# A change to a kernel

A Trainium2 kernel in raw Bass. Each change is traced through the code before it is run; then its result is given, and at the end why.

## The inputs

From the reference program:

~~~python
D_MODEL = 1024
BATCH = 1
SEQ = 256
DEPTH = 1
N_HEADS = 8
QK_NOPE_DIM = 64
QK_ROPE_DIM = 32
V_HEAD_DIM = 64
Q_LORA_RANK = 256
KV_LORA_RANK = 128
ATTN_WIDTH = N_HEADS * V_HEAD_DIM
CONV_WIDTH = 512
CONV_K = 3
N_BRANCH = 2
BRANCH_WIDTH = 512
D_FF = 2816
N_SUB = 3
ROPE_THETA = 10000.0
Q_BLOCK = 128
EPS = 1e-6
IN_COLS = Q_LORA_RANK + KV_LORA_RANK + QK_ROPE_DIM + 3 * CONV_WIDTH + N_BRANCH * D_MODEL
GRID_W = 64
HEAD_DIM_A = 128
N_Q_HEADS_A = 8
N_KV_HEADS_A = 2
HEAD_DIM_B = 64
N_HEADS_PER_DIL = 4
DIL_PAIRS = ((128, 1), (512, 4), (2048, 16))
N_HEADS_B = N_HEADS_PER_DIL * len(DIL_PAIRS)
BAND_BLOCK = 64
N_REL_BUCKETS = 32
REL_MAX_DIST = 1024
D_FF_2 = 4 * D_MODEL
D_PLE = 256
NORM_EPS = 1e-6
NEG_INF = -1e30
SPLIT_SIZES = (
    N_Q_HEADS_A * HEAD_DIM_A,
    N_KV_HEADS_A * HEAD_DIM_A,
    N_KV_HEADS_A * HEAD_DIM_A,
    N_HEADS_B * HEAD_DIM_B,
    N_HEADS_B * HEAD_DIM_B,
    N_HEADS_B * HEAD_DIM_B,
    D_MODEL,
    D_MODEL,
)
def setup_inputs(seed=0):
    out = dict(first_inputs(seed))
    for name, value in second_inputs(seed + 1).items():
        if name != "x":
            out[name + "_2"] = value
    return out
def setup_inputs(seed=0):
    import zlib
    import numpy as np
    out = dict(_drawn_inputs(seed))
    spreads = {}
    factors = {'b_ada': 2.871,
     'q_a_norm': 8.0,
     'kv_a_norm': 8.0,
     'q_norm_nope': 8.0,
     'k_norm_nope': 8.0,
     'q_norm_rope': 8.0,
     'k_norm_rope': 8.0,
     'norm_mix_g_2': 7.644,
     'b_gate_2': 21.684,
     'q_norm_g_2': 8.0,
     'k_norm_g_2': 8.0,
     'norm_ple_g_2': 200.0,
     'norm_mlp_g_2': 5.835,
     'p_2': 3.428,
     'w_ple_gate_2': 4.888,
     'w_ple_2': 3.437}
    for name, (base, spread) in spreads.items():
        noise = np.random.default_rng([zlib.crc32(name.encode()), seed]).standard_normal(out[name].shape)
        drawn = base * np.exp(spread * noise) if base else spread * noise
        out[name] = __import__('jax').numpy.asarray(drawn.astype(out[name].dtype))
    for name, factor in factors.items():
        out[name] = (out[name] * factor).astype(out[name].dtype)
    return out
~~~

## The kernel

This version passes the check below. Parts that the changes do not touch are left out, as marked.

~~~python
from contextlib import ExitStack
import numpy as np
import concourse.bass as bass
from concourse import mybir
from concourse.alu_op_type import AluOpType as ALU
F32, F32R, I32, BF16 = mybir.dt.float32, mybir.dt.float32r, mybir.dt.int32, mybir.dt.bfloat16
FN = mybir.ActivationFunctionType
AXIS = mybir.AxisListType
NR, NS = 4, 4
U = 2048
D, T, NF, NH1 = 1024, 256, 8, 22
EPS = 1e-6
# ... lines 13 to 23 left out
def unit_list():
# ... lines 25 to 30 left out
    def ada(*ids):
        return ("ada", [("ada", i, 0, 1024) for i in ids])
    def ada_pairs(first, n):
        return [ada(first + i, first + i + 1) for i in range(0, n, 2)]
# ... lines 35 to 48 left out
    for k in range(8):
        out.append(ada(8 + k, k))
# ... lines 51 to 84 left out
            ("conv_out", 2), ("gates", 1), ("gates", 2), ("gates", 0), ("gates", 3), ("gates", 4), ("gates", 5),
            ("gates", 6), ("gates", 7)]
ADA_1 = [1, 3, 4, 5, 8, 10, 11, 13, 13, 15, 17, 17, 19, 19, 21, 23]
ADA_2 = [0, 4, 4, 4, 13, 14, 15, 19]
# ... lines 89 to 95 stand in the diff
HEADS_AT, KEYS_AT, ATTENTION_AT = (37, 53), 75, 70
TURN_K, TURN_Q, TURN_B = (20, 10), (13, 7), (3, 10)
COLS = [("b_ada", 72), ("norm_w", 24), ("q_a", 2), ("kv_a", 1), ("wq", 1), ("wk", 1), ("conv", 12), ("b_gate", 16),
        ("mix_g", 8), ("mlp_g", 8), ("ple_g", 8)]
ROWS = [("q_rope", 32), ("k_rope", 32), ("q_g", 128), ("k_g", 128), ("fin_g", 1024)]
CONS = [("ident", 128), ("ones", 128), ("invn", 4), ("invh", 48), ("invf", 16)]
# ... lines 102 to 105 left out
    out, at = {}, 0
# ... lines 107 to 121 left out
class Issued:
    def __init__(self, ins):
        self.ins = ins
    def then_inc(self, signal, n):
        if self.ins is not None:
            self.ins.then_inc(signal.sem, n)
class Engine:
    def __init__(self, e):
        self.e, self.passed = e, {}
    def wait_ge(self, signal, value):
        if self.passed.get(signal.name, 0) < value:
            self.passed[signal.name] = value
            if self.e is not None:
                self.e.wait_ge(signal.sem, value)
    def activation(self, o, i, func=FN.Copy, **kw):
        return Issued(self.e and self.e.activation(o, i, func, **kw))
    def tensor_tensor(self, *a):
        return Issued(self.e and self.e.tensor_tensor(*a))
    def tensor_scalar(self, *a, **kw):
        return Issued(self.e and self.e.tensor_scalar(*a, **kw))
# ... lines 142 to 149 left out
    def memset(self, *a):
        return Issued(self.e and self.e.memset(*a))
    def reciprocal(self, *a):
        return Issued(self.e and self.e.reciprocal(*a))
    def matmul(self, o, w, m, start, stop):
        return Issued(self.e and self.e.matmul(o, w, m, start=start, stop=stop, skip_group_check=True))
# ... lines 156 to 161 left out
        self.ap, self.before = ap, before
# ... lines 163 to 172 left out
class Ring:
    def __init__(self, bufs):
        self.bufs, self.i = bufs, 0
    def take(self):
# ... lines 177 to 181 left out
        raise AssertionError("every piece is held")
class Memory:
    def __init__(self, nc, ctx, wts, xt, c_in, pos, cols_in, rows_in, cons_in, cons2_in, relb, pT, scratch, out):
# ... lines 185 to 192 left out
        self.x = sb("x", [128, NF, T])
        self.h = sb("h", [128, 2, NF, T + 2], F32R)
# ... lines 195 to 198 left out
        self.csil = sb("csil", [128, 1024])[:, :]
        self.junk = sb("junk", [128, 1024], BF16)[:, :]
        self.con = sb("con", [128, NCON])
# ... lines 202 to 207 left out
        self.acc = sb("acc", [128, T])[:, :]
        self.rbc = sb("rbc", [128, T])[:, :]
# ... lines 210 to 227 left out
        self.ident, self.ones = self.kc("ident"), self.kc("ones")
# ... lines 229 to 238 left out
    def kc(self, name):
        a, b = OK[name]
        return self.con[:, a:b]
# ... lines 242 to 244 left out
    def reg(self, kb, n, dt=None):
        assert kb * 256 + n <= RK * 256
        key = (kb, n, dt)
        if key not in self.regs:
            name = f"R{kb}_{n}" + ("" if dt is None else "r")
            self.regs[key] = self.nc.alloc_sbuf_tensor_at(name, [128, n], dt or F32, offset=self.R0 + kb * 1024)
        return self.regs[key][:, :]
# ... lines 252 to 258 left out
    def hk2(self, k):
        return self.h[:, 0, k, :], self.h[:, 1, k, :]
    def half(self, w, p):
        n = self.widths[self.wunits[w]]
# ... lines 263 to 268 stand in the diff
        return self.reg(36 + 3 * t, 768).rearrange("p (h d) -> p h d", h=8)
    def qrs(self):
        return self.reg(56, 512)
    def v1(self, t):
# ... lines 273 to 317 left out
    def up(self, name, *events, by=1):
        s = self.m.sema(name)
        s.n += by
        for ev in events:
            self.m.events[ev] = (name, s.n)
        self.own = s, s.n
        return s, by
    def at(self, *event):
        if event not in self.m.events:
            assert self.e.e is None, event
            return self.m.sema("early"), 0
        name, n = self.m.events[event]
        return self.m.sema(name), n
# ... lines 331 to 336 left out
class Plan:
    def __init__(self, m):
        self.m, self.steps = m, []
        self.loads, self.taken, self.w, self.cur, self.used, self.lead = 0, 0, 0, None, 0, 0
        self.pend, self.split, self.hold = [], set(), False
        self.apart, self.late = False, set()
# ... lines 343 to 350 left out
    def add(self, name, *args):
        self.steps.append((name, args))
# ... lines 353 to 356 left out
    def take_unit(self):
        i = self.taken
        self.taken += 1
        kind, blocks = self.m.units[i]
        if kind == "ada":
            self.pend += [("ada", i, b, n) for b, (_, n, _, _) in enumerate(blocks)]
        else:
            w = self.m.windex[i]
            self.add("hi", i, w, (0,) if self.apart else (0, 1))
            if self.apart:
                self.late.add(w)
            self.pend += [("lo", i, w, p) for p in range(2)]
    def fill(self, n=1):
        for _ in range(0 if self.hold else n):
            self.piece()
    def piece(self):
        if self.pend:
            name, i, *a = self.pend.pop(0)
            if name == "lo" and a[0] in self.late:
                self.late.remove(a[0])
                self.add("hi", i, a[0], (1,))
            self.add(name, i, *a)
            if name == "lo":
                self.split.add(tuple(a))
            if not self.pend or self.pend[0][1] != i:
                self.load()
    def flush(self):
        while self.pend:
            self.piece()
    def need(self, n):
        m = self.m
        if self.cur is None:
            last = m.wunits[min(self.w + self.lead, len(m.wunits) - 1)]
            while self.taken <= last:
                while len(self.pend) > (AHEAD if self.lead else 0):
                    self.piece()
                self.take_unit()
# ... lines 394 to 396 left out
        for part in range(self.used * 2 // width, -(-(self.used + n) * 2 // width)):
            while (self.cur, part) not in self.split:
                self.piece()
    def went(self, n):
# ... lines 401 to 403 left out
        before = self.tiles
        self.tiles += n // 128
        if self.lead and self.tiles // PACE > before // PACE and len(self.pend) > KEEP and not self.hold:
            self.piece()
# ... lines 408 to 426 left out
    def square(self, st, f, permuted=False):
        b = self.m.tq.take() if f else None
        self.add("square", st, f, b, permuted)
        if f == 0:
            return
        if f < NF - 1:
            self.fill()
            self.add("sum_squares", st, f, b)
            done(b, ("acc", st, f))
        else:
            self.last_square = b
    def token_factor(self, st, on_pool=False):
        bank = self.m.banks[7].take()
# ... lines 440 to 444 left out
    def x_norm(self, st, on_pool=False):
        bank = self.token_factor(st, on_pool)
        if st == "f1":
# ... lines 448 to 454 left out
    def norm_rows(self, norm, func=FN.Copy):
        st, bank, diag = norm
# ... lines 457 to 459 left out
        self.add("rbc", st, bank, func)
        done(bank, ("rbc", st))
    def hx(self, st, f, permuted=False):
        self.add("hx_hi", st, f, permuted)
        self.fill()
        self.add("hx_lo", st, f, permuted)
    def glu_evac(self, st, bank, j):
        s, q = self.m.tq.take(), self.m.tq.take()
        self.add("silu", st, j, bank, s)
        self.fill()
# ... lines 470 to 473 left out
        self.fill()
        self.add("hid_lo", st, j, q)
        done(q, ("hid", st, j))
    def glu2(self, st, bk, j, between=None):
# ... lines 478 to 484 left out
    def glu_evac2(self, st, banks, j):
# ... lines 486 to 492 left out
        self.fill()
# ... lines 494 to 497 left out
        self.fill()
# ... lines 499 to 509 left out
    def residual(self, st, f, bank, nst, permuted=False, shift=None):
# ... lines 511 to 514 left out
        self.square(nst, f, permuted)
# ... lines 516 to 519 left out
    def first_ffn(self):
        m = self.m
        B, tq = m.banks, m.tq
        self.add("zeros")
        self.add("load_x")
# ... lines 525 to 530 stand in the diff
            self.add("spread_c", i, cb[i])
# ... lines 532 to 563 stand in the diff
                self.lead = 1
            for j in range(8):
                for i in range(2):
                    self.mm(128, "up", "f1", j, k, i, bk[j])
                if k == 7:
                    if j in TAKE_AFTER:
                        self.take_unit()
                    self.glu_evac("f1", bk[j], j)
        self.lead = NS - 1
        ring = Ring(B[0:7])
        for j in range(8, NH1):
            bank = ring.take()
            for k in range(8):
                for i in range(2):
                    self.mm(128, "up", "f1", j, k, i, bank)
            self.glu_evac("f1", bank, j)
# ... lines 580 to 585 left out
        self.add("exp_ready")
        self.add("gcol", 0, 0.5)
        self.add("acol", 1, range(8))
        for f, bank in self.down("f1", ring, NH1, "down"):
            self.residual("f1", f, bank, "m1", shift=1)
    def mixer_1(self):
# ... lines 592 to 621 left out
        for i in range(3):
# ... lines 623 to 626 left out
            self.add("c_hi", i, cbuf[i // 2])
            if i == 1:
                self.add("c_squares", sqs[0])
            self.fill()
            self.add("c_lo", i, cbuf[i // 2])
        self.add("kr_shifted", cbuf[1], zbs[3])
        done(zbs[3], ("kr_shifted",))
        done(cbuf[0], ("c_lo", 1))
        def c_sums():
# ... lines 636 to 639 left out
            done(cbuf[1], ("c_sums",), ("c_lo", 2))
# ... lines 641 to 647 left out
        def conv_in(i, between):
# ... lines 649 to 658 left out
            self.fill()
            self.add("conv_u", i, xs, zc, y)
            self.add("conv_tap", i, y)
            self.fill()
# ... lines 663 to 666 left out
        def conv_out(i, between):
# ... lines 668 to 670 left out
            for n in range(2):
# ... lines 672 to 677 left out
                self.fill()
# ... lines 679 to 797 left out
        self.apart = False
# ... lines 799 to 813 left out
        for f, bank in self.down("m1", bk, 8, "down_1"):
# ... lines 815 to 840 left out
        for f, bank in self.down("f2", bk, NH1, "down"):
# ... lines 842 to 1004 left out
        for f, bank in self.down("m2", bk, 8, "down_2"):
# ... lines 1006 to 1138 left out
class Sync(Program):
    def run(self):
        steps = {"load_c": self.load_c, "load_con": self.load_con, "load": self.load,
# ... lines 1142 to 1150 left out
    def load_con(self):
        m, e = self.m, self.e
        e.dma_start(m.con[:, :], m.cons_in[:, :]).then_inc(*self.up("con_in", ("con",), by=16))
        e.dma_start(m.cols[:, :], m.cols_in[:, :]).then_inc(*self.up("cols_in", ("cols",), by=16))
    def load(self, i):
        m, e = self.m, self.e
        if i >= NR:
            kind, blocks = m.units[i - NR]
            if kind == "ada":
                e.wait_ge(*self.at("ada", blocks[-1][1]))
            else:
                e.wait_ge(*self.at("lo", m.windex[i - NR], 1))
# ... lines 1163 to 1170 left out
    def load_mask(self):
        m, e = self.m, self.e
        e.wait_ge(*self.at("x", "f1", 7))
# ... lines 1174 to 1228 left out
class Tensor(Program):
    def run(self):
        steps = {"spread_c": self.spread_c, "keep_busy": self.keep_busy, "token_sums": self.token_sums, "spread": self.spread, "up": self.up_tile,
# ... lines 1232 to 1241 left out
        for name, args in self.plan.steps:
            if name in steps:
                steps[name](*args)
    def weights(self, n):
# ... lines 1246 to 1250 left out
        for part in range(a * 2 // width, -(-(a + n) * 2 // width)):
            e.wait_ge(*self.at("lo", self.cur, part))
        return m.ring[:, s, 0, a:a + n], m.ring[:, s, 1, a:a + n]
    def went(self, ins, n, *events):
# ... lines 1255 to 1258 left out
        if events:
            ins.then_inc(*self.up("products", *events))
# ... lines 1261 to 1268 left out
    def wide_tile(self, o, x, start, stop, *events):
        e = self.e
        w = self.weights(128)
        e.matmul(o.rearrange("p (s n) -> p s n", s=2), w[0], x, start, stop)
# ... lines 1273 to 1282 stand in the diff
        z = m.zeros()
        for _ in range(IDLE[n]):
            e.matmul(m.banks[6].ap[:, 0:128], z, z, True, True)
    def token_sums(self, st, bank, sq):
# ... lines 1287 to 1297 stand in the diff
            e.matmul(b[:, 256 + 2 * i:258 + 2 * i], m.acc[:, 128 * i:128 * (i + 1)], m.ones[:, 0:2], i == 0, False)
        e.wait_ge(*self.at("square", st, 7))
        e.matmul(b[:, 256:258], sq.ap[:, 0:128], m.ones[:, 0:2], False, True)
        e.matmul(b[:, 258:260], sq.ap[:, 128:256], m.ones[:, 0:2], False, True).then_inc(
            *self.up("token_sums", ("sums", st)))
    def spread(self, st, i, bank, g):
        m, e = self.m, self.e
        e.wait_ge(*self.at("diagonal", st, i))
        e.matmul(bank.ap[:, 128 * i:128 * (i + 1)], m.ones, g.ap[:, 0:128], i == 0, True).then_inc(
# ... lines 1307 to 1355 left out
    def project(self, name, k, i, n, banks):
# ... lines 1357 to 1362 left out
        ins = self.product(banks[i].ap[0:n, 0:T + 2], w, self.m.hk2(k), k == 0, k == 7)
        self.went(ins, n, *([("project", name)] if k == 7 and i == len(banks) - 1 else []))
    def c_sums(self, b, sqs, cbuf):
# ... lines 1366 to 1368 left out
        for i in range(2):
            if i == 1:
                e.wait_ge(*self.at("c_square", 2))
            for t in range(2):
                e.matmul(b.ap[:, 4 * i + 2 * t:4 * i + 2 * t + 2], sqs[i].ap[:, 128 * t:128 * t + 128], m.ones[:, 0:2],
# ... lines 1374 to 1378 left out
    def queries(self, k, qn, qr):
# ... lines 1380 to 1382 left out
        e.wait_ge(*self.at("c_lo", k))
        for t in range(2):
# ... lines 1385 to 1388 left out
            ins = self.product(qr.ap[:, 256 * t:256 * t + 256], at, (w[0][:, 512:768], w[1][:, 512:768]),
                               k == 0 and t == 0, k == 1)
        self.went(ins, 768, *([("queries",)] if k == 1 else []))
    def keys(self, kn, v_b):
# ... lines 1393 to 1395 left out
        e.wait_ge(*self.at("c_lo", 2))
        for t in range(2):
# ... lines 1398 to 1400 left out
            ins = self.product(v_b[t].ap, at, (w[0][:, 512:1024], w[1][:, 512:1024]), True, True)
        self.went(ins, 1024, ("keys",))
    def turn_heads(self, src, hp, b):
        m, e = self.m, self.e
        self.turn(b)
        for i in range(2):
            for t in range(2):
# ... lines 1408 to 1414 left out
                ins = e.transpose(b.ap[0:96, c:c + 128], nat[:, 2 * hp + i, :], m.ident)
        ins.then_inc(*self.up("heads_turned", ("turn_heads", src, hp)))
# ... lines 1417 to 1432 left out
    def pv_1(self, hp, o, pts):
# ... lines 1434 to 1437 left out
        for part in range(2):
            for i, pt in enumerate(pts):
# ... lines 1440 to 1442 left out
                else:
                    ins = e.matmul(a[:, 128:256], m.v1(1)[:, 64 * h:64 * h + 64], pt.ap[:, 256:384], False, True)
        ins.then_inc(*self.up("pv1_ready", ("pv_1", hp)))
# ... lines 1446 to 1462 left out
    def natural(self, name, k, n, b):
# ... lines 1464 to 1468 left out
        for i in range(2):
            at = a[0][:, 128 * i:128 * (i + 1)], a[1][:, 128 * i:128 * (i + 1)]
            ins = self.product(b[i].ap[:, 0:n], at, w, k == 0, k == 7)
        self.went(ins, n, *([("natural", name)] if k == 7 else []))
    def turn_2(self, name, b, src):
# ... lines 1474 to 1481 left out
        for i in range(2 if name[0] == "kA" else 4):
            ins = e.transpose(b.ap[:, 128 * i:128 * i + 128], src.ap[:, 128 * i:128 * i + 128], m.ident)
        ins.then_inc(*self.up("qk_turned", ("turn_2", name)))
# ... lines 1485 to 1494 left out
    def turn_pa(self, n, b, p):
# ... lines 1496 to 1498 left out
        for i, c in enumerate((0, 2, 1, 3)):
            ins = e.transpose(b.ap[:, 128 * i:128 * i + 128], p.ap[:, 128 * c:128 * c + 128], m.ident)
        ins.then_inc(*self.up("pA_turned", ("turn_pA", n)))
# ... lines 1502 to 1510 left out
    def scores_b(self, n, *banks):
# ... lines 1512 to 1517 left out
        for g in range(3):
            i = 2 * g + a
            for side, b in enumerate(banks):
# ... lines 1521 to 1523 left out
                ins = e.matmul(o, m.QB()[rows, i, 128 * t:128 * t + 128], k, g == 0, True)
        ins.then_inc(*self.up("scoresB_ready", ("scores_B", n)))
    def turn_pb(self, n, b, p):
# ... lines 1527 to 1529 left out
        for i in range(4):
            ins = e.transpose(b.ap[:, 128 * i:128 * i + 128], p.ap[:, 128 * i:128 * i + 128], m.ident)
        ins.then_inc(*self.up("pB_turned", ("turn_pB", n)))
    def pv_b(self, n, o_bank, pts):
# ... lines 1534 to 1541 left out
        for i in range(4):
            v = m.vB(i if i < 2 else t)
            for side, pt in enumerate(pts):
                s = 2 * a + side + (0 if i < 2 else 4 * (i - 1))
                ins = e.matmul(o_bank.ap[64 * side:64 * side + 64, c:c + 128], v[:, 64 * s:64 * s + 64],
                               pt.ap[:, 128 * i:128 * i + 128], i == 0, i == 3)
        ins.then_inc(*self.up("pvB_ready", ("pv_B", n)))
# ... lines 1549 to 1572 left out
    def embed(self, c, k, banks):
# ... lines 1574 to 1578 left out
        for t in range(2):
            p = [a[:, T * k + 128 * t:T * k + 128 * t + 128] for a in m.p_pair()]
            ins = self.product(banks[t].ap, p, w, k == 0, k == 1)
        self.went(ins, 512, *([("embed", c)] if k == 1 else []))
    def embed_gate(self, k, banks):
# ... lines 1584 to 1588 left out
        for t in range(2):
            h = [a[:, 128 * t:128 * t + 128] for a in m.hk(k)]
            ins = self.product(banks[t].ap, h, w, k == 0, k == 7)
        self.went(ins, 512, *([("ple", 0), ("ple", 1)] if k == 7 else []))
    def last_gate(self, n, k, bank):
# ... lines 1594 to 1598 left out
        for part in range(2):
            e.wait_ge(*self.at("lo", w, part))
# ... lines 1601 to 1603 left out
        ins = self.product(bank.ap[:, a - 512:b - 512], h, ws, k == 0, k == 7)
        if k == 7:
            ins.then_inc(*self.up("products", ("ple", n)))
# ... lines 1607 to 1614 left out
X_OF = {"m1": "f1", "f2": "m1", "m2": "f2", "ml": "m2", "pl": ("ml", 1)}
NORM_BEFORE = {"m1": "f1", "f2": "m1", "m2": "f2", "ml": "m2"}
SUB = {"f1": 0, "m1": 1, "f2": 2}
def gain_of(m, st, f):
    if st in ("m1", "f2"):
        i = 8 * SUB[st] + f
        return m.acol[:, i:i + 1]
    return m.cc({"m2": "mix_g", "ml": "mlp_g", "pl": "ple_g"}[st], f)
def hx_tiles(m, st, f, permuted):
    src, (hi, lo) = m.x[:, f, :], m.hk(f)
    return (perm(src), classes(hi), classes(lo)) if permuted else (src, hi, lo)
# ... lines 1626 to 1632 stand in the diff
                 "conv_shift": self.conv_shift, "conv_tap": self.conv_tap, "conv_xs": self.conv_xs, "conv_gate_shift": self.conv_gate_shift,
                 "conv_hi": self.conv_hi, "gate_shift": self.gate_shift, "gate_tanh": self.gate_tanh,
                 "q_out": self.q_out, "qr_out": self.qr_out, "v_out": self.v_out, "k_out": self.k_out,
                 "head_squares": self.head_squares, "heads_kr": self.heads_kr, "turned_heads": self.turned_heads,
# ... lines 1637 to 1645 left out
        for name, args in self.plan.steps:
            if name in steps:
                steps[name](*args)
    def hi(self, i, w, parts):
# ... lines 1650 to 1653 left out
        for p in parts:
            a, b = m.half(w, p)
            e.activation(m.ring[:, w % NS, 0, a:b], m.raw[:, i % NR, a:b]).then_inc(
                *self.up("weights_hi", ("hi", w, p)))
    def load_x(self):
        m, e = self.m, self.e
        e.dma_start(m.x[:, 0:4, :], m.xt[:, 0:4, :]).then_inc(*self.up("x0_in", ("x_in", 0), by=16))
        e.dma_start(m.x[:, 4:8, :], m.xt[:, 4:8, :]).then_inc(*self.up("x1_in", ("x_in", 1), by=16))
    def silu_c(self):
        m, e = self.m, self.e
# ... lines 1664 to 1669 stand in the diff
        e.activation(m.csil[:, 512 * i:512 * i + 512], bank.ap).then_inc(*self.up("c_silu", ("csil", i)))
# ... lines 1671 to 1677 stand in the diff
        if f:
            self.turn(b)
        else:
            e.wait_ge(*self.at("sums", NORM_BEFORE[st]))
        o, x = b.ap if f else m.acc, m.x[:, f, :]
        if permuted:
            o, x = classes(o), perm(x)
        e.activation(o, x, FN.Square).then_inc(
            *self.up("squares", ("square", st, f), *([] if f else [("acc", st, 0)])))
    def rbc(self, st, bank, func):
        m, e = self.m, self.e
        e.wait_ge(*self.at("spread", st, 1))
        e.activation(m.rbc, bank.ap[:, 0:T], func).then_inc(*self.up("factors_ready", ("rbc", st)))
    def acol_0(self, k):
# ... lines 1692 to 1694 left out
        e.wait_ge(*self.at("ada", 8 + k))
        e.activation(m.acol[:, k:k + 1], m.mod[:, 8 + k:9 + k], FN.Identity, scale=w, bias=w).then_inc(
            *self.up("first_scales", ("acol", 0, k)))
    def h_hi(self, k):
        m, e = self.m, self.e
        e.wait_ge(*self.at("xr", k))
        e.wait_ge(*self.at("ada", k))
        e.activation(m.hk(k)[0], m.reg(44 + k, 256), FN.Identity, bias=m.mod[:, k:k + 1]).then_inc(
            *self.up("h_hi", ("h_hi", k)))
    def hx_hi(self, st, f, permuted):
        m, e = self.m, self.e
        src, hi, _ = hx_tiles(m, st, f, permuted)
        e.wait_ge(*self.at("x", X_OF[st], f))
        if st in ("m1", "f2"):
            e.wait_ge(*self.at("acol", SUB[st]))
        e.activation(hi, src, scale=gain_of(m, st, f)).then_inc(*self.up("h_hi", ("hx_hi", st, f)))
    def shift_hi(self, sub):
        m, e = self.m, self.e
        e.wait_ge(*self.at("ada", 24 * sub + 7))
        shift = m.mod[:, 24 * sub:24 * sub + 8].unsqueeze(2).to_broadcast([128, 8, 2])
        e.activation(m.h[:, 0, :, T:T + 2], shift).then_inc(*self.up("shift_hi", ("shift_hi", sub)))
    def silu(self, st, j, bank, s):
# ... lines 1717 to 1719 left out
        e.activation(s.ap, bank.ap[:, 0:T], FN.Silu).then_inc(*self.up("silu", ("silu", st, j)))
# ... lines 1721 to 1724 left out
    def rope_sin(self, b):
        e = self.e
        e.wait_ge(*self.at("rope_angles"))
        e.activation(b.ap[:, 96:128], b.ap[:, 64:96], FN.Sin).then_inc(*self.up("sines"))
        e.activation(b.ap[:, 128:160], b.ap[:, 64:96], FN.Sin, scale=0.5).then_inc(*self.up("sines", ("rope_sin",)))
# ... lines 1730 to 1735 left out
    def c_square(self, i, q, zb, sq):
        e = self.e
        if i != 1:
            self.turn(sq)
        e.wait_ge(*self.at("c_scaled", i))
        e.activation(sq.ap[:, T * (i % 2):T * (i % 2) + T], q.ap, FN.Square, bias=zb.ap[:, 0:1]).then_inc(
            *self.up("c_squares", ("c_square", i)))
    def c_hi(self, i, c):
        e = self.e
        e.wait_ge(*self.at("c_normed", i))
        e.activation(self.m.pair(16 + 2 * i)[0], c.ap[:, T * (i % 2):T * (i % 2) + T]).then_inc(
            *self.up("c_hi", ("c_hi", i)))
    def c_sums_out(self, b, kn):
# ... lines 1749 to 1753 left out
        for t in range(2):
            e.activation(kn.ap[:, 96 + 32 * t:128 + 32 * t], kn.ap[:, 8 + 32 * t:40 + 32 * t], FN.Square,
# ... lines 1756 to 1762 left out
    def conv_xs(self, i, xs, zx):
        e = self.e
        e.wait_ge(*self.at("conv_shift", i, 0))
        e.activation(xs.ap, xs.ap, FN.Identity, bias=zx.ap[:, 0:1]).then_inc(*self.up("conv_xs", ("conv_xs", i)))
# ... lines 1767 to 1781 left out
    def exp_ready(self):
        m, e = self.m, self.e
        e.wait_ge(*self.at("con"))
        e.activation(m.smx[0:1, 0, 7:8], m.ones[0:1, 0:1], FN.Exp).then_inc(*self.up("scalar_own"))
# ... lines 1786 to 1790 left out
    def gate_tanh(self, f, i, q, zb):
# ... lines 1792 to 1795 left out
        e.activation(m.gates1(f)[:, T * i:T * i + T], q.ap, FN.Tanh, scale=0.5, bias=zb.ap[:, 0:1]).then_inc(
# ... lines 1797 to 1814 left out
    def head_squares(self, n, t, b, on_act):
        e = self.e
        if on_act:
# ... lines 1818 to 1820 left out
            e.activation(by_head(b.ap[:, 0:8 * w]), src, FN.Square).then_inc(
# ... lines 1822 to 1859 left out
    def gate_silu(self, st, j, s, zb):
# ... lines 1861 to 1863 left out
        e.activation(s.ap, s.ap, FN.Silu, bias=zb.ap[:, 0:1]).then_inc(*self.up("silu", ("gate_silu", st, j)))
    def ka_square(self, t, b, s):
# ... lines 1866 to 1868 left out
        e.activation(s.ap[:, 0:256], b.ap[:, 0:256], FN.Square).then_inc(*self.up("head_squares", ("kA_square", t)))
# ... lines 1870 to 1873 left out
    def qa_square(self, g, t, b, s):
# ... lines 1875 to 1877 left out
        e.activation(s.ap, b.ap, FN.Square).then_inc(*self.up("head_squares", ("qA_square", g, t)))
# ... lines 1879 to 1914 left out
        at = 0
# ... lines 1916 to 1926 left out
    def exp_b(self, n, s, p):
# ... lines 1928 to 1930 left out
        e.activation(p.ap, s.ap, FN.Exp, scale=-1.0, bias=m[:, 2:3], accum_out=m[:, 4:5]).then_inc(
# ... lines 1932 to 1943 left out
    def gate2_tanh(self, f, q):
# ... lines 1945 to 1947 left out
        e.activation(q.ap, q.ap, FN.Tanh, scale=0.5, bias=m.bhalf[:, f:f + 1]).then_inc(
# ... lines 1949 to 1974 left out
    def x_square(self, t, h, b):
# ... lines 1976 to 1979 left out
        e.activation(m.junk[:, 512 * t:512 * t + 512], b.ap, FN.Square, accum_out=m.fst[:, t, h:h + 1]).then_inc(
            *self.up("squares", ("x_square", t, h)))
# ... lines 1982 to 1984 left out
    def ple_tanh(self, n, bank, q):
# ... lines 1986 to 1990 left out
        e.activation(q.ap[:, 0:b - a], bank.ap[:, a % 512:a % 512 + b - a], FN.Tanh, scale=m.fst[:, t, 6:7]).then_inc(
            *self.up("gate_tanh", ("ple_tanh", n)))
    def final_square(self, n):
# ... lines 1994 to 2001 left out
        e.activation(m.junk[:, j:j + b - a], m.xn(t)[:, a:b], FN.Square, accum_out=m.fst[:, t, c:c + 1]).then_inc(
            *self.up("squares", ("final_square", n)))
# ... lines 2004 to 2020 left out
class Elementwise(Program):
# ... lines 2022 to 2043 left out
    def diagonal_of(self, st, i, g, s):
        m, e = self.m, self.e
        self.turn(g)
        e.wait_ge(*self.at("con"))
        e.wait_ge(*self.at("factor", st))
        e.tensor_scalar(g.ap[:, 0:128], m.ident, m.nst[:, 1, i:i + 1], 1.0 / s, ALU.mult, ALU.mult).then_inc(
            *self.up("diagonal_" + self.steps_done, ("diagonal", st, i)))
# ... lines 2051 to 2057 stand in the diff
                 "shift_lo": self.shift_lo, "c_scaled": self.c_scaled, "c_normed": self.c_normed,
                 "c_squares": self.c_squares, "c_lo": self.c_lo, "kr_shifted": self.kr_shifted, "conv_x": self.conv_x,
                 "conv_c": self.conv_c, "conv_u": self.conv_u, "conv": self.conv, "conv_gate": self.conv_gate, "conv_gated": self.conv_gated, "conv_lo": self.conv_lo,
                 "gate_in": self.gate_in, "head_squares": self.head_squares, "head_sums": self.head_sums,
# ... lines 2062 to 2077 left out
        for name, args in self.plan.steps:
            if name in steps:
                steps[name](*args)
    def ada(self, i, b, n):
        m, e = self.m, self.e
        e.wait_ge(*self.at("unit", i))
        e.wait_ge(*self.at("csil", 0))
        e.wait_ge(*self.at("csil", 1))
# ... lines 2086 to 2088 left out
        e.tensor_tensor_reduce(m.junk, m.raw[:, i % NR, 1024 * b:1024 * (b + 1)], m.csil, 1.0, m.cc("b_ada", n),
                               ALU.mult, ALU.add, m.mod[:, n:n + 1]).then_inc(*self.up("modulation", ("ada", n)))
        self.junk_done = self.last()
    def lo(self, i, w, p):
        m, e = self.m, self.e
        a, b = m.half(w, p)
# ... lines 2095 to 2106 stand in the diff
        e.wait_ge(*self.at("square", st, f))
        e.wait_ge(*self.at("acc", st, f - 1))
        e.tensor_tensor(m.acc, m.acc, b.ap, ALU.add).then_inc(*self.up("squares_summed", ("acc", st, f)))
    def token_factor(self, st, bank, on_pool):
# ... lines 2111 to 2137 left out
    def acol(self, sub, fs):
# ... lines 2139 to 2142 left out
        e.wait_ge(*self.at("ada", c + n - 1))
        e.scalar_tensor_tensor(m.acol[:, i:i + n], m.mod[:, c:c + n], 1.0, m.cc("norm_w", i, n), ALU.add,
                               ALU.mult).then_inc(*self.up("scales", ("acol", sub)))
    def xr(self, k):
        m, e = self.m, self.e
        e.wait_ge(*self.at("x_in", k // 4))
        e.wait_ge(*self.at("rbc", "f1"))
        e.wait_ge(*self.at("acol", 0, k))
        e.scalar_tensor_tensor(m.reg(44 + k, 256), m.x[:, k, :], m.acol[:, k:k + 1], m.rbc, ALU.mult,
                               ALU.mult).then_inc(*self.up("xr", ("xr", k)))
    def h_lo(self, k):
        m, e = self.m, self.e
        hi, lo = m.hk(k)
        e.wait_ge(*self.at("h_hi", k))
        e.scalar_tensor_tensor(lo, m.reg(44 + k, 256), m.mod[:, k:k + 1], hi.bitcast(F32), ALU.add,
                               ALU.subtract).then_inc(*self.up("h_lo", ("h", "f1", k)))
# ... lines 2159 to 2163 left out
    def hid_lo(self, st, j, q):
        e = self.e
        hi, lo = self.m.pair(2 * j)
        e.wait_ge(*self.at("hid_hi", st, j))
        e.tensor_tensor(lo, q.ap, hi.bitcast(F32), ALU.subtract).then_inc(*self.up("hidden_lo", ("hid", st, j)))
    def rope_angles(self, b):
# ... lines 2170 to 2173 left out
        e.wait_ge(*self.at("con"))
# ... lines 2175 to 2214 left out
    def gcol(self, sub, factor):
        m, e = self.m, self.e
        a = 24 * sub + 16
        e.wait_ge(*self.at("ada", a + 7))
# ... lines 2219 to 2230 left out
    def hx_lo(self, st, f, permuted):
        m, e = self.m, self.e
        src, hi, lo = hx_tiles(m, st, f, permuted)
        e.wait_ge(*self.at("hx_hi", st, f))
        e.scalar_tensor_tensor(lo, src, gain_of(m, st, f), hi.bitcast(F32), ALU.mult, ALU.subtract).then_inc(
            *self.up("h_lo", ("h", st, f)))
    def shift_lo(self, sub):
# ... lines 2238 to 2240 left out
        e.tensor_tensor(m.h[:, 1, :, T:T + 2], shift, m.h[:, 0, :, T:T + 2].bitcast(F32), ALU.subtract).then_inc(
            *self.up("shift_lo", ("shift", sub)))
    def c_scaled(self, i, bank, q):
# ... lines 2244 to 2246 left out
        e.wait_ge(*self.at("rbc", "m1"))
        e.wait_ge(*self.at("c_shift", i))
        e.tensor_tensor(o, bank.ap[0:n, 0:T], m.rbc[0:n, :], ALU.mult).then_inc(*self.up("c_scaled", ("c_scaled", i)))
# ... lines 2250 to 2257 left out
    def c_squares(self, sq):
        e = self.e
        e.wait_ge(*self.at("c_square", 1))
        e.tensor_tensor(sq.ap[:, 0:T], sq.ap[:, 0:T], sq.ap[:, T:2 * T], ALU.add).then_inc(
            *self.up("c_squares_summed", ("c_squares",)))
    def c_lo(self, i, c):
        e = self.e
        hi, lo = self.m.pair(16 + 2 * i)
        e.wait_ge(*self.at("c_hi", i))
        e.tensor_tensor(lo, c.ap[:, T * (i % 2):T * (i % 2) + T], hi.bitcast(F32), ALU.subtract).then_inc(
# ... lines 2268 to 2273 left out
    def conv_x(self, i, bank, xs):
# ... lines 2275 to 2277 left out
        e.tensor_tensor(xs.ap, bank.ap[:, 0:T], m.rbc, ALU.mult).then_inc(*self.up("conv_x", ("conv_x", i)))
    def conv_c(self, i, bank, y):
        m, e = self.m, self.e
        self.turn(y)
        e.tensor_tensor(y.ap[:, T:2 * T], bank.ap[:, 0:T], m.rbc, ALU.mult).then_inc(*self.up("conv_c", ("conv_c", i)))
# ... lines 2283 to 2299 left out
    def conv_gate(self, i, n, bank, y):
# ... lines 2301 to 2303 left out
        e.tensor_tensor(y.ap[:, T:2 * T], bank.ap[:, 0:T], m.rbc, ALU.mult).then_inc(
# ... lines 2305 to 2311 left out
    def conv_lo(self, n, y):
        e = self.e
        hi, lo = self.m.pair(2 * n)
        e.wait_ge(*self.at("conv_hi", n))
        e.tensor_tensor(lo, y.ap[:, 0:T], hi.bitcast(F32), ALU.subtract).then_inc(*self.up("conv_lo", ("conv_lo", n)))
    def gate_in(self, f, i, bank, q):
# ... lines 2318 to 2320 left out
        e.tensor_tensor(q.ap, bank.ap[:, 0:T], m.rbc, ALU.mult).then_inc(*self.up("gate_in", ("gate_in", f, i)))
# ... lines 2322 to 2389 left out
    def o_lo_1(self, hp, bank):
        e = self.e
        hi, lo = self.m.pair(28 + 2 * hp)
        e.wait_ge(*self.at("o_hi_1", hp))
        e.tensor_tensor(lo, bank.ap[:, 0:T], hi.bitcast(F32), ALU.subtract).then_inc(*self.up("o_lo", ("o_1", hp)))
# ... lines 2395 to 2406 left out
    def merged_lo(self, f, q):
        e = self.e
        hi, lo = self.m.pair(8 + 2 * f)
        e.wait_ge(*self.at("merged_hi", f))
        e.tensor_tensor(lo, q.ap, hi.bitcast(F32), ALU.subtract).then_inc(*self.up("hidden_lo", ("merged_lo", f)))
    def gate_scaled(self, st, j, bank, s):
        m, e = self.m, self.e
        self.turn(s)
        e.wait_ge(*self.at("rbc", st))
        e.wait_ge(*self.at("shifts", st, j, 1))
        e.tensor_tensor(s.ap, bank.ap[:, 0:T], m.rbc, ALU.mult).then_inc(
            *self.up("gate_scaled", ("gate_scaled", st, j)))
    def up_scaled(self, st, j, bank, q):
        m, e = self.m, self.e
        self.turn(q)
        e.tensor_tensor(q.ap, bank.ap[:, 0:T], m.rbc, ALU.mult).then_inc(*self.up("up_scaled", ("up_scaled", st, j)))
# ... lines 2423 to 2531 left out
    def o_lo_a(self, h, o):
        e = self.e
        hi, lo = self.m.pair(2 * h)
        e.wait_ge(*self.at("o_hi_A", h))
        e.tensor_tensor(lo, o.ap[:, 0:256], hi.bitcast(F32), ALU.subtract).then_inc(*self.up("o_lo", ("o_A", h)))
# ... lines 2537 to 2562 left out
    def o_lo_b(self, t, o):
# ... lines 2564 to 2566 left out
        e.tensor_tensor(m.OB(1)[:, :, c], o.ap.rearrange("p (a n) -> p a n", a=2)[:, :, c],
                        m.OB(0)[:, :, c].bitcast(F32), ALU.subtract).then_inc(*self.up("o_lo", ("o_B", t)))
    def gate2_in(self, f, bank, q):
        m, e = self.m, self.e
        self.turn(q)
        e.wait_ge(*self.at("rbc", "m2"))
        e.wait_ge(*(self.at("gate_a", f) if f < 8 else self.at("gate_b", f - 8)))
        e.tensor_tensor(q.ap, bank.ap[:, 0:T], m.rbc, ALU.mult).then_inc(*self.up("gate_in", ("gate2_in", f)))
# ... lines 2575 to 2590 left out
    def sum_lo_2(self, f, p):
        e = self.e
        hi, lo = self.m.pair(2 * f)
        e.wait_ge(*self.at("sum_hi_2", f))
        e.tensor_tensor(lo, p.ap, hi.bitcast(F32), ALU.subtract).then_inc(*self.up("hidden_lo", ("sum_lo_2", f)))
# ... lines 2596 to 2613 left out
    def hid2_lo(self, half, f, q):
# ... lines 2615 to 2617 left out
        e.tensor_tensor(dst[:, :, 1, :], q.ap.rearrange("p (t n) -> p t n", t=2), dst[:, :, 0, :].bitcast(F32),
                        ALU.subtract).then_inc(*self.up("hidden_lo", ("hid2", half, f)))
    def p_lo(self):
        m, e = self.m, self.e
        hi, lo = m.p_pair()
        e.wait_ge(*self.at("p_hi"))
        e.tensor_tensor(lo, m.reg(32, 512), hi.bitcast(F32), ALU.subtract).then_inc(*self.up("p_lo", ("p_lo",)))
    def down_scaled(self, half, f, bank, q):
        m, e = self.m, self.e
        self.turn(q)
        e.wait_ge(*self.at("rbc", "ml"))
# ... lines 2629 to 2635 left out
        e.tensor_tensor(q.ap, src, m.rbc, ALU.mult).then_inc(
# ... lines 2637 to 2713 left out
class Gpsimd(Elementwise):
    steps_done = "pool_own"
    def run(self):
        steps = {"zeros": self.zeros, "token_factor": self.token_factor, "diagonal": self.diagonal,
                 "c_factors": self.c_factors}
        for name, args in self.plan.steps:
# ... lines 2720 to 2726 stand in the diff
        for n in range(3):
            e.wait_ge(*self.last())
            self.tt(a, z, z, ALU.mult)
# ... lines 2730 to 2791 left out
def host_constants():
    f = np.float32
    c = {"ident": np.eye(128), "ones": np.ones((128, 128))}
# ... lines 2795 to 2799 left out
    d = {"mask": np.concatenate([np.zeros((128, 128)), np.where(j <= i, 0.0, -1e30)], 1)}
# ... lines 2801 to 2809 left out
    onehot = np.zeros((128, 512))
    onehot[rel_bucket(r), np.arange(512)] = 1.0
    onehot[:, 511] = 0.0
    band = np.zeros((128, 512))
# ... lines 2814 to 2822 left out
def host_layout(v):
# ... lines 2824 to 2827 left out
    m = {
        "ada": v["w_ada"][0].T, "w13a": v["ffn_w13"][0, 0], "w2a": v["ffn_w2"][0, 0], "w13b": v["ffn_w13"][0, 1],
# ... lines 2830 to 2838 left out
    at = 0
# ... lines 2840 to 2849 left out
    ones = np.ones(64, f)
# ... lines 2851 to 2879 left out
~~~

## The check

Each version is built for the chip and then run in the instruction-level simulator with its race detector on. The run must end, and the outputs must be finite and agree with the reference within bounds. A version can fail by a data race, a semaphore race, a deadlock, NaN or inf, wrong values, a read of memory that it has not written, or a refusal by the build. The simulator fills memory that was never written with NaN and refuses most reads of bytes that still belong to an earlier tile.

## Change 1, to the kernel above

~~~diff
--- before.py
+++ after.py
@@ -89,7 +89,7 @@
 ADA_3 = [5, 6, 9, 17]
 PACE, AHEAD, KEEP = 4, 3, 2
 TAKE_AFTER = (1, 2, 3)
-IDLE = (8, 6, 10)
+IDLE = (10, 5, 10)
 SUMS_AT = (1, 3)
 PLE_PARTS = [(0, 0, 512, 2), (1, 0, 512, 2), (0, 512, 1024, 3), (1, 512, 768, 3), (1, 768, 1024, None)]
 STEP_1, STEP_A, STEP_B = 7, 11, 10.5
@@ -263,6 +263,10 @@
         return n * p // 2, n * (p + 1) // 2
     def zeros(self):
         return self.reg(0, 128)
+    def one_row(self):
+        return self.reg(2, 128, F32R)[0:1, :]
+    def c_parts(self):
+        return self.reg(44, 1024, F32R)[0:1, :], self.reg(48, 1024, F32R)[0:1, :]
     def qnat(self, t):
         return self.reg(28 + 3 * t, 768).rearrange("p (h d) -> p h d", h=8)
     def knat(self, t):
@@ -525,6 +529,7 @@
         self.add("load_c")
         self.add("load_con")
         self.add("silu_c")
+        self.add("c_parts")
         self.add("keep_busy", 0)
         cb = [B[i].take() for i in range(2)]
         for i in range(2):
@@ -532,32 +537,34 @@
         for _ in range(NR):
             self.load()
         self.add("load_rows")
-        for f in range(NF):
+        for f in range(0, NF, 2):
             self.add("square_0", f)
             if f:
                 self.add("sum_squares_0", f)
         for i in range(2):
             self.add("csil", i, cb[i])
             done(cb[i], ("csil", i))
+        self.take_unit()
+        self.piece()
+        self.add("acol_0", 0)
         self.last_square = None
         norm = self.x_norm("f1")
-        self.take_unit()
         self.flush()
+        self.apart = True
         self.take_unit()
         self.norm_rows(norm)
+        self.apart = False
         self.add("keep_busy", 2)
         bk = [b.take() for b in B]
         for k in range(8):
             if k:
                 self.take_unit()
                 self.flush()
+                self.add("acol_0", k)
                 self.take_unit()
-            self.add("acol_0", k)
             self.add("xr", k)
             self.fill()
             self.add("h_hi", k)
-            if k:
-                self.fill()
             self.add("h_lo", k)
             self.flush()
             if k == 7:
@@ -1273,10 +1280,11 @@
         self.went(e.matmul(o[:, 0:T], w[1], x[:, 0, :], False, stop), 128, *events)
     def spread_c(self, i, bank):
         m, e = self.m, self.e
-        e.wait_ge(*self.at("silu_c"))
-        e.wait_ge(*self.at("con"))
-        c = m.reg(52, 1024)[0:1, 512 * i:512 * i + 512]
-        e.matmul(bank.ap, m.ones[0:1, :], c, True, True).then_inc(*self.up("c_spread", ("spread_c", i)))
+        e.wait_ge(*self.at("c_hi"))
+        hi, lo = (a[:, 512 * i:512 * i + 512] for a in m.c_parts())
+        e.matmul(bank.ap, m.one_row(), hi, True, False)
+        e.wait_ge(*self.at("c_lo"))
+        e.matmul(bank.ap, m.one_row(), lo, False, True).then_inc(*self.up("c_spread", ("spread_c", i)))
     def keep_busy(self, n):
         m, e = self.m, self.e
         e.wait_ge(*self.at("zeros"))
@@ -1287,11 +1295,14 @@
         m, e = self.m, self.e
         self.turn(bank)
         b = bank.ap
-        e.wait_ge(*self.at("acc", st, NF - 2 if sq else NF - 1))
+        e.wait_ge(*self.at("acc", st, NF - 2))
         if not sq:
+            e.wait_ge(*self.at("con"))
+            both = m.reg(36, 512)
             for i in range(2):
-                ins = e.matmul(b[:, 256 + 2 * i:258 + 2 * i], m.acc[:, 128 * i:128 * (i + 1)], m.ones[:, 0:2], i == 0,
-                               True)
+                for h in range(2):
+                    ins = e.matmul(b[:, 256 + 2 * i:258 + 2 * i], both[:, 256 * h + 128 * i:256 * h + 128 * (i + 1)],
+                                   m.ones[:, 0:2], i + h == 0, h == 1)
             ins.then_inc(*self.up("token_sums", ("sums", st)))
             return
         for i in range(2):
@@ -1626,7 +1637,7 @@
 B_PARTS = {"kB0": [("k", 0, 4)], "kqB": [("k", 4, 2), ("q", 4, 2)], "qB0": [("q", 0, 4)]}
 class Scalar(Program):
     def run(self):
-        steps = {"exp_ready": self.exp_ready, "hi": self.hi, "load_x": self.load_x, "silu_c": self.silu_c, "csil": self.csil, "square_0": self.square_0, "rbc": self.rbc, "acol_0": self.acol_0, "h_hi": self.h_hi,
+        steps = {"exp_ready": self.exp_ready, "hi": self.hi, "load_x": self.load_x, "silu_c": self.silu_c, "c_parts": self.c_parts, "csil": self.csil, "square_0": self.square_0, "rbc": self.rbc, "acol_0": self.acol_0, "h_hi": self.h_hi,
                  "silu": self.silu, "hid_hi": self.hid_hi, "rope_sin": self.rope_sin, "hx_hi": self.hx_hi,
                  "square": self.square, "shift_hi": self.shift_hi, "c_shift": self.c_shift,
                  "c_square": self.c_square, "c_hi": self.c_hi, "c_sums_out": self.c_sums_out,
@@ -1664,6 +1675,10 @@
         c = m.reg(52, 1024)[0:1, :]
         e.wait_ge(*self.at("c"))
         e.activation(c, c, FN.Silu).then_inc(*self.up("c_silu", ("silu_c",)))
+    def c_parts(self):
+        m, e = self.m, self.e
+        e.wait_ge(*self.at("silu_c"))
+        e.activation(m.c_parts()[0], m.reg(52, 1024)[0:1, :]).then_inc(*self.up("c_silu", ("c_hi",)))
     def csil(self, i, bank):
         m, e = self.m, self.e
         e.wait_ge(*self.at("spread_c", i))
@@ -1671,7 +1686,8 @@
     def square_0(self, f):
         m, e = self.m, self.e
         e.wait_ge(*self.at("x_in", f // 4))
-        e.activation(m.reg(36 + f, 256), m.x[:, f, :], FN.Square).then_inc(*self.up("squares", ("square", "f1", f)))
+        e.activation(m.reg(36 + f, 512).rearrange("p (f t) -> p f t", f=2), m.x[:, f:f + 2, :], FN.Square).then_inc(
+            *self.up("squares", ("square", "f1", f)))
     def square(self, st, f, b, permuted):
         m, e = self.m, self.e
         e.wait_ge(*self.at("x", X_OF[st], f))
@@ -2051,7 +2067,7 @@
 class Vector(Elementwise):
     steps_done = "vector_own"
     def run(self):
-        steps = {"ada": self.ada, "lo": self.lo, "sum_squares_0": self.sum_squares_0, "sum_squares": self.sum_squares,
+        steps = {"ada": self.ada, "lo": self.lo, "c_parts": self.c_parts, "sum_squares_0": self.sum_squares_0, "sum_squares": self.sum_squares,
                  "token_factor": self.token_factor, "diagonal": self.diagonal, "acol": self.acol, "xr": self.xr,
                  "h_lo": self.h_lo, "glu": self.glu, "hid_lo": self.hid_lo, "rope_angles": self.rope_angles,
                  "rope_table": self.rope_table, "gcol": self.gcol, "residual": self.residual, "hx_lo": self.hx_lo,
@@ -2095,12 +2111,20 @@
         e.wait_ge(*self.at("hi", w, p))
         e.tensor_tensor(m.ring[:, w % NS, 1, a:b], m.raw[:, i % NR, a:b], m.ring[:, w % NS, 0, a:b].bitcast(F32),
                         ALU.subtract).then_inc(*self.up("weights_lo", ("lo", w, p)))
+    def c_parts(self):
+        m, e = self.m, self.e
+        hi, lo = m.c_parts()
+        e.wait_ge(*self.at("c_hi"))
+        e.tensor_tensor(lo, m.reg(52, 1024)[0:1, :], hi.bitcast(F32), ALU.subtract).then_inc(
+            *self.up("c_rest", ("c_lo",)))
     def sum_squares_0(self, f):
         m, e = self.m, self.e
+        both = m.reg(36, 512)
+        e.wait_ge(*self.at("square", "f1", 0))
         e.wait_ge(*self.at("square", "f1", f))
-        if f > 1:
-            e.wait_ge(*self.at("acc", "f1", f - 1))
-        e.tensor_tensor(m.acc, m.acc if f > 1 else m.reg(36, 256), m.reg(36 + f, 256), ALU.add).then_inc(
+        if f > 2:
+            e.wait_ge(*self.at("acc", "f1", f - 2))
+        e.tensor_tensor(both, both, m.reg(36 + f, 512), ALU.add).then_inc(
             *self.up("squares_summed", ("acc", "f1", f)))
     def sum_squares(self, st, f, b):
         m, e = self.m, self.e
@@ -2720,7 +2744,8 @@
             if name in steps:
                 steps[name](*args)
     def zeros(self):
-        self.e.memset(self.m.zeros(), 0.0).then_inc(*self.up("zeros", ("zeros",)))
+        self.e.memset(self.m.zeros(), 0.0).then_inc(*self.up("zeros"))
+        self.e.memset(self.m.one_row(), 1.0).then_inc(*self.up("zeros", ("zeros",)))
     def rsqrt(self, v, z, a, event):
         e = self.e
         self.ts(z.bitcast(I32), v.bitcast(I32), -0.5, ALU.mult, 1597463007.0, ALU.add)
~~~

### Trace

1. The diff in order.
- `IDLE` alters dummy matmul counts into bank 6.
- `one_row` is `reg(2, 128, F32R)[0:1]`; `c_parts` is row 0 of `reg(44, 1024, F32R)` and `reg(48, 1024, F32R)`.
- `first_ffn`: new step `c_parts`; squares at f = 0, 2, 4, 6; first `take_unit`, one `piece` and `acol_0` 0 moved ahead of the norm; `apart` set for the first weight unit; `acol_0` k moved; one `fill` dropped.
- `spread_c`: two F32R matmuls per bank, waits on `c_hi` and `c_lo`, `con` and `silu_c` waits gone.
- `token_sums`: reads `reg(36, 512)` instead of `acc`, four matmuls, new `con` wait.
- Scalar and Vector gain `c_parts`; `square_0` covers two features; `sum_squares_0` adds 512 columns in place.
- `zeros` on GpSimd issues a second memset.

2. Bytes. `reg` puts kb at `R0 + kb * 1024`. `zeros` is 0 to 512 B; `one_row` is 2048 to 2560 B. Squares: f = 0 covers kb 36 to 38, f = 2 38 to 40, f = 4 40 to 42, f = 6 42 to 44. `c_parts` covers 44 to 48 and 48 to 52; the silu row `reg(52, 1024)` is 52 to 56. All are disjoint while alive. Register names carry an "r" for a given dtype, so `R44_1024r` is a new name.

3. Does anything overwrite these too early? `xr` k writes `reg(44 + k, 256)`, kb 44 up to 52, over the c parts. It waits for `("rbc", "f1")`. Scalar's `rbc` follows `csil` 0 and 1 in its queue, and each `csil` waits for `spread_c` i, whose increment sits on the second (lo) matmul. Vector's own read of hi precedes `xr` and fed `c_lo`. So both parts are consumed first.
`one_row` shares bytes with `pair(2)` (hidden j = 1), written after the up products, later on Tensor than `spread_c`. `reg(36, 512)` is now read by Tensor; `pair(36)` belongs to hidden j = 18, behind products issued after `token_sums`. The Trainium skill's TensorE page says matmuls start and complete in program order, so the order holds.

4. `zeros` semaphore. The first memset does `up("zeros")`, count 1, with no event; the second does `up("zeros", ("zeros",))`, count 2. `keep_busy` waits for 2, which needs both increments whichever core finishes first. Does `spread_c` know about `one_row`? It has no such wait itself, but the plan places `keep_busy` 0 before it, and that step has `e.wait_ge(*self.at("zeros"))` on the same Tensor queue.

5. The c chain. `c_silu` counts: `silu_c` 1, `c_hi` 2, `csil` 3 and 4, all by Scalar. Scalar's `c_parts` waits for 1 and writes hi. Vector's waits for 2, which follows the silu, and subtracts hi from row 52 into lo; increment on `c_rest`. Tensor waits for 2, then for `c_rest` 1. Do the events clash with the later `("c_hi", i)` and `("c_lo", i)`? Tuples `("c_hi",)` and `("c_lo",)` have length 1, so the keys differ. The method name `c_parts` lives on Memory, Scalar and Vector separately, and both run methods list it.

6. `spread_c` values. Weight [1,128] F32R, moving [1,512] F32R, output [128,512] fp32, exactly one bank. The first has start True, the second start False on the same columns, so bits set by hi make lo accumulate. The result is 1·hi + 1·lo, the silu within rounding. Both operands share F32R, and hi and lo are outputs of Activation and of `tensor_tensor` into F32R, as `hi` and `lo` of the weights are. The memset of 1.0 through an F32R view is the one new kind of write; the printed code has no other such memset, and the Trainium skill does not say whether that dtype is barred there. The value 1.0 is exact in any case.

7. Squares. `square_0` f waits for `x_in` f // 4: f = 2 needs features 2 and 3, half 0; f = 4 and 6 need half 1. Input [128,2,256], output rearranged `p (f t)`, 512 columns: shapes agree.
`sum_squares_0` 2 waits for squares 0 and 2; 4 waits for square 4 and `acc` 2; 6 for `acc` 4. Every named event is made. After it, columns 0 to 255 hold the even features' sum and 256 to 511 the odd ones'. The in-place output names the same elements as its first input.

8. `token_sums` for f1. `last_square` is None, so the not-sq branch runs; it waits for `("acc", "f1", 6)`, made by the last trip. (i,h): (0,0) start True clears the bank's bits and writes 256:258; (0,1) adds; (1,0) start False finds 258:260 clear and overwrites; (1,1) adds. Slices for i = 1 are 128:256 and 384:512, the right tokens. `m.ones` is now covered by the added `con` wait.
With sq set the awaited value was already NF - 2. Does another printed line want `("acc", "f1", 7)` or `("square", "f1", 7)`? The sq branch names f = 7 only for later norms. `acc` is next written by Scalar's m1 square 0 after `sums`.

9. The lost `con` wait in `spread_c`: its operand is no longer in `con`. Later Tensor readers come after `token_sums` in the queue, and the diagonal writer waits for `con` itself.

10. Order and deadlock. Scalar: squares, `csil`, `acol_0` 0, hi of the first weight, `rbc`. `acol_0` 0 waits for `("ada", 8)`. Is that the block done by the single `piece`? `ada(8 + k, k)` lists 8 first. Vector: `c_parts`, three sums, ada 8 (needs both `csil`), then the factor. `csil` needs Tensor's `spread_c`, which needs Vector's earlier `c_parts`. No cycle. The unit list's start stands in omitted lines, but the old take-flush-take order agrees with ada first.
Trip k = 1: ada unit, flush (ada 9 and 1), `acol_0` 1, weight unit, `xr`, `h_hi`; every awaited ada is queued on Vector before `xr` 1. k = 7 is alike.

11. `apart`. The first weight unit queues hi part 0 and enters `late`; `fill` after `xr` 0 pops lo 0, first adding hi (1,), so Scalar gets part 1 before `h_hi` 0, and Vector gets lo 0 after `xr` 0. `flush` then adds lo 1. Tensor's `weights` waits per part. Could Scalar's hi part 1 block? Vector's lo 0 needs only part 0; `h_hi` waits for `xr` 0, already queued ahead. The dropped `fill` is covered by the `flush` right after `h_lo`. `apart` returns to False before trip 0, so the later weights taken in `first_ffn` queue both halves.

12. `IDLE` changes only counts of matmuls with start True into bank 6, before the banks are taken for `up`.

13. No fault follows from the printed lines. The riskiest new access is `xr` over the c parts, closed by `csil` waiting for `("spread_c", i)` ahead of `rbc`. What remains is the F32R memset at build, which nothing printed condemns. The forecast is that the version should pass.

Verdict before the run: it passes the check (chance of passing: 77 in 100).

### Result

The version was refused by the build.

~~~text
AssertionError: memset: ap has dtype dt.float32r, which MEMSET cannot write (the compiler back end fails NEFF generation with NCC_IXCG864, an ISA check); memset a float32 bitcast of the access pattern instead, ap.bitcast(dt.float32), which fills it with the constant's float32 bits (a float32r matmul truncates the low 12 mantissa bits of whatever the tile holds)
  line 2816, in _: Gpsimd(m, plan, e).run()
  line 2745, in run: steps[name](*args)
  line 2748, in zeros: self.e.memset(self.m.one_row(), 1.0).then_inc(*self.up("zeros", ("zeros",)))
  line 151, in memset: return Issued(self.e and self.e.memset(*a))
~~~

## Trying a fix

Steps 6 and 13 of the trace name this place, the memset of 1.0 through an F32R view, but leave its legality open. The message settles it: the `ap` that `zeros` on GpSimd hands to `memset` is `self.m.one_row()`, made by `reg(2, 128, F32R)`, and MEMSET cannot write float32r. The other memset there writes `reg(0, 128)`, plain F32, and builds.

~~~diff
--- before.py
+++ after.py
@@ -2746,5 +2746,5 @@
     def zeros(self):
         self.e.memset(self.m.zeros(), 0.0).then_inc(*self.up("zeros"))
-        self.e.memset(self.m.one_row(), 1.0).then_inc(*self.up("zeros", ("zeros",)))
+        self.e.memset(self.m.one_row().bitcast(F32), 1.0).then_inc(*self.up("zeros", ("zeros",)))
     def rsqrt(self, v, z, a, event):
         e = self.e
~~~

The bitcast keeps the address and the 512 bytes, and the memset now has dtype float32, as the message asks. The bits of 1.0 have an all-zero mantissa, so the float32r matmul loses nothing. `spread_c` still reads the F32R view, and the increments of `zeros` are unchanged. What could still show is a fault behind this one: a producer rule for float32r operands, or a race in the changed schedule that the build never reached. Chance of passing: 84 in 100.

The patched version passed the check.

The run confirms that the dtype of the memset's view was the only thing that stopped the build, and that the changed schedule passes the simulator; the patched version was not run on a chip. The patch cures the fault: the same bytes are written as float32, with both `zeros` increments kept. It gives up no overlap and no part of the change. The printed lines show no other memset through an F32R view.

## Why change 1 failed

The fault is a dtype that the builder bars for one instruction, whatever the constant. The rule comes from the message. Before the change the one memset in `zeros` filled `return self.reg(0, 128)`, which names no dtype and so falls to `dt or F32` in `reg`. The float32r writes printed elsewhere are made by activations and elementwise instructions, to which this rule does not apply.

On a chip. The build refuses this version, so no program exists and nothing reaches a chip.

The trace in hindsight. Step 6 went wrong. It singled out "The memset of 1.0 through an F32R view is the one new kind of write", noted that no other such memset is printed, and then fell back on the value: "The value 1.0 is exact in any case." Exactness answers a different question from whether the instruction may write that dtype. Step 13 named the memset as what remained but passed it with "nothing printed condemns". `reg(2, 128, F32R)` beside `reg(0, 128)` showed that the two memsets differ in dtype, which was a reason to lower the forecast. The writes that step 6 compared, those of Activation and `tensor_tensor`, say nothing about MEMSET.

Step 4 also covered the second memset, but only its semaphore count and its order before `spread_c`. Both hold, and the patched version relies on them unchanged. Step 3 placed `pair(2)` and `pair(36)` on the bytes of `one_row` and the squares, though the body of `pair` is not printed; that overlap is unproven.

To carry over. MEMSET cannot write a float32r access pattern, whatever the constant. When a change adds a memset, check the dtype of the view that it writes; a tile declared `F32R` can be filled through a float32 bitcast of the same bytes. Activations and elementwise results written to float32r tiles are no evidence for it.
